# A change to a kernel

A Trainium2 kernel in Tile. Each change is traced through the code before it is run; then its result is given, and at the end why.

## The inputs

From the reference program:

~~~python
D_MODEL = 1024
BATCH = 1
SEQ = 512
DEPTH = 2
N_MIXERS = 2
N_NSA_LAYERS = (DEPTH + 1) // 2
N_HGRN_LAYERS = DEPTH // 2
NSA_HEADS = 16
NSA_KV_GROUPS = 4
NSA_GROUP_SIZE = NSA_HEADS // NSA_KV_GROUPS
NSA_HEAD_DIM = D_MODEL // NSA_HEADS
NSA_Q_DIM = NSA_HEADS * NSA_HEAD_DIM
NSA_KV_DIM = NSA_KV_GROUPS * NSA_HEAD_DIM
NSA_IN_DIM = NSA_Q_DIM + 6 * NSA_KV_DIM + 3 * NSA_HEADS
CMP_BLOCK = 32
CMP_STRIDE = 16
SEL_BLOCK = 64
N_SELECT = 8
WINDOW = 512
Q_BLOCK = 32
FORCED_SCORE = 1.0e4
REL_BUCKETS = 32
REL_MAX_DISTANCE = 1024
HGRN_EXPAND = 128
HGRN_HEADS = D_MODEL // HGRN_EXPAND
HGRN_KEY_DIM = HGRN_EXPAND
HGRN_VALUE_DIM = D_MODEL // HGRN_HEADS
HGRN_F_DIM = HGRN_HEADS * HGRN_KEY_DIM
HGRN_IN_DIM = 2 * HGRN_F_DIM + 2 * D_MODEL
HGRN_CHUNK = 32
MOE_GROUPS = 4
MOE_EXPERTS_PER_GROUP = 4
MOE_EXPERTS = MOE_GROUPS * MOE_EXPERTS_PER_GROUP
MOE_TOP_K = 2
MOE_FF = 512
MOE_ROW_BLOCK = 128
NORM_EPS = 1e-6
kernel_name = 'hybrid_nsa_hgrn2_hier_moe_adaln'
def setup_inputs(seed: int = 0) -> dict:
    key = jax.random.key(seed)
    ks = jax.random.split(key, 24)
    f32 = jnp.float32
    D = D_MODEL
    def nrm(k, shape, s):
        return jax.random.normal(k, shape, f32) * s
    return {
        'x': nrm(ks[0], (BATCH, SEQ, D), 1.0),
        'c': nrm(ks[1], (BATCH, D), 1.0),
        'ada_w': nrm(ks[2], (DEPTH, 2, D, 3 * D), 0.5 * D ** -0.5),
        'ada_b': nrm(ks[3], (DEPTH, 2, 3 * D), 0.01),
        'norm_g': 1.0 + nrm(ks[4], (DEPTH, 2, D), 0.01),
        'rel_bias': nrm(ks[5], (REL_BUCKETS, NSA_HEADS), 0.5),
        'nsa_w_in': nrm(ks[6], (N_NSA_LAYERS, D, NSA_IN_DIM), D ** -0.5),
        'nsa_q_gain': 1.0 + nrm(ks[7], (N_NSA_LAYERS, NSA_HEAD_DIM), 0.01),
        'nsa_k_gain': 1.0 + nrm(ks[8], (N_NSA_LAYERS, 3, NSA_HEAD_DIM), 0.01),
        'nsa_cmp_pe': nrm(ks[9], (N_NSA_LAYERS, 2, CMP_BLOCK, NSA_HEAD_DIM), 0.02),
        'nsa_cmp_w1': nrm(ks[10], (N_NSA_LAYERS, 2, CMP_BLOCK * NSA_HEAD_DIM, NSA_HEAD_DIM),
                          (CMP_BLOCK * NSA_HEAD_DIM) ** -0.5),
        'nsa_cmp_w2': nrm(ks[11], (N_NSA_LAYERS, 2, NSA_HEAD_DIM, NSA_HEAD_DIM), NSA_HEAD_DIM ** -0.5),
        'nsa_w_out': nrm(ks[12], (N_NSA_LAYERS, NSA_Q_DIM, D), NSA_Q_DIM ** -0.5),
        'hgrn_w_in': nrm(ks[13], (N_HGRN_LAYERS, D, HGRN_IN_DIM), D ** -0.5),
        'hgrn_lower_bounds': 1.0 + nrm(ks[14], (DEPTH, HGRN_F_DIM), 0.1),
        'hgrn_out_gain': 1.0 + nrm(ks[15], (N_HGRN_LAYERS, HGRN_VALUE_DIM), 0.01),
        'hgrn_w_out': nrm(ks[16], (N_HGRN_LAYERS, D, D), D ** -0.5),
        'moe_router_group': nrm(ks[17], (DEPTH, D, MOE_GROUPS), D ** -0.5),
        'moe_router_expert': nrm(ks[18], (DEPTH, D, MOE_EXPERTS), D ** -0.5),
        'moe_w1': nrm(ks[19], (DEPTH, MOE_EXPERTS, D, MOE_FF), D ** -0.5),
        'moe_w3': nrm(ks[20], (DEPTH, MOE_EXPERTS, D, MOE_FF), D ** -0.5),
        'moe_w2': nrm(ks[21], (DEPTH, MOE_EXPERTS, MOE_FF, D), MOE_FF ** -0.5),
    }
def setup_inputs(seed=0):
    import zlib
    import numpy as np
    out = dict(_drawn_inputs(seed))
    spreads = {}
    factors = {'ada_b': 3.454,
     'norm_g': 6.011,
     'nsa_q_gain': 8.0,
     'nsa_k_gain': 8.0,
     'nsa_cmp_pe': 8.0,
     'hgrn_lower_bounds': 8.0,
     'hgrn_out_gain': 8.0}
    for name, (base, spread) in spreads.items():
        noise = np.random.default_rng([zlib.crc32(name.encode()), seed]).standard_normal(out[name].shape)
        drawn = base * np.exp(spread * noise) if base else spread * noise
        out[name] = jnp.asarray(drawn.astype(out[name].dtype))
    for name, factor in factors.items():
        out[name] = (out[name] * factor).astype(out[name].dtype)
    return out
~~~

## The kernel

This version passes the check below. Parts that the changes do not touch are left out, as marked.

~~~python
import math
from contextlib import ExitStack
import concourse.bass as bass
import concourse.tile as tile
from concourse import mybir
from concourse.masks import make_identity
from concourse._compat import with_exitstack
F32 = mybir.dt.float32
F32R = mybir.dt.float32r
BF16 = mybir.dt.bfloat16
I32 = mybir.dt.int32
AF = mybir.ActivationFunctionType
ALU = mybir.AluOpType
AX = mybir.AxisListType
T = 512
D = 1024
NT = T // 128
NK = D // 128
# ... lines 19 to 31 left out
PINS = len(PINNED)
BEFORE = 2
HSTREAM = 1.25
HADA = 0.45
HPRIO = 600
MPRIO = 400
# ... lines 38 to 44 stand in the diff
ROWS = 1 + sum(CAPS)
SPILL = 1536
HG_RATIO = 1.3
PBUFS = 6
PSPLIT = 3
AHEAD = 2
LEAD = 44
TOGETHER = 4000
BLOCKS = {128: [(0, 64), (64, 64)], 96: [(0, 64), (64, 32)], 64: [(0, 64)]}
@with_exitstack
def kernel_body(ctx: ExitStack, tc: tile.TileContext, I, out, dbg=None, upto="all"):
    nc = tc.nc
    dbg = dbg or {}
    const = ctx.enter_context(tc.tile_pool(name="const", bufs=1))
    ring = ctx.enter_context(tc.tile_pool(name="ring", bufs=RING))
    small = ctx.enter_context(tc.tile_pool(name="small", bufs=4))
    dram = ctx.enter_context(tc.tile_pool(name="dram", bufs=1, space=bass.MemoryType.DRAM))
    psum = ctx.enter_context(tc.tile_pool(name="psum", bufs=1, space=bass.MemoryType.PSUM))
    def sb(name, side="left", bufs=1):
        return tc.tile_pool(name=name, bufs=bufs, side=side, reuse_waits="tile")
    def mm_ps(name):
        return psum.tile([128, 512], F32, tag="mm", bufs=3, name=name)
    def tp_ps(name):
        return psum.tile([128, 512], F32, tag="tp", bufs=3, name=name)
    def acc_ps(name):
        return psum.tile([128, 512], F32, tag="acc", bufs=2, name=name)
    def dump(name, ap, rows=slice(None)):
        if name in dbg:
            nc.sync.dma_start(out=dbg[name][rows], in_=ap)
    def load_w(src, pool=ring, eng=nc.sync):
        w = pool.tile([128, 8, 512], F32, tag="w", name="w")
        loads.append(eng.dma_start(out=w, in_=src))
# ... lines 77 to 79 left out
    yd = dram.tile([ROWS + SPILL, D], F32, name="yd")
    xnd = dram.tile([T, D], F32, name="xnd")
    ident = const.tile([128, 128], F32, name="ident")
# ... lines 83 to 87 left out
    def cs(name):
        a, n = CST[name]
        return cst[:, a:a + n]
# ... lines 91 to 94 left out
        nc.scalar.activation(dst, src, AF.Exp, scale=-1.0)
        nc.vector.tensor_scalar(dst, dst, 1.0, None, op0=ALU.add)
# ... lines 97 to 114 left out
    def edge(ins, other, sync=False):
        tc.add_manual_dep(ins.ins, other.ins.name,
                          mybir.DependencyInfo(mybir.DependencyClass.Sync if sync else mybir.DependencyClass.NoSync,
                                               mybir.DependencyReason.DATA), reason="side by side")
    def side_by_side(makes):
        first = last = makes[0]()
        for make in makes[1:]:
            with tc.high_priority(offset=TOGETHER):
                ins = make()
            edge(ins, last)
            last = ins
        return first
    mods = {}
# ... lines 128 to 130 left out
    def ada_parts(l, s):
        aw = I["ada_w"][l, s]
        mod = const.tile([128, 16], F32, name=f"mod{l}{s}")
        gg = const.tile([128, 2, 128], F32, name=f"gg{l}{s}")
        mods[l, s] = mod
# ... lines 136 to 144 left out
        def part(t, w):
# ... lines 146 to 155 left out
            row = small.tile([128, 128], F32, tag="adarow", bufs=2, name="adarow")
# ... lines 157 to 166 left out
    def in_turn(parts, ahead, wpool=ring):
        q = []
        for load, part in parts:
            q.append((part, load(wpool)))
            if len(q) > ahead:
                part, w = q.pop(0)
                yield from part(w)
        for part, w in q:
            yield from part(w)
    def gate_row(gg, t):
        ps = tp_ps("gate_ps")
# ... lines 178 to 189 left out
    def rms_rows(dst, src, n, order=None):
        ss = small.tile([128, 1], F32, tag="ss", name="ss")
        nc.scalar.activation(dst, src, AF.Square, accum_out=ss)
        nc.vector.tensor_scalar(ss, ss, 1.0 / n, EPS, op0=ALU.mult, op1=ALU.add)
        rs = small.tile([128, 1], F32, tag="rs", name="rs")
        normed.append(nc.gpsimd.tensor_tensor(rs, ss, mhalf, op=ALU.pow))
# ... lines 196 to 202 left out
    def norm_T(pool, work, mod, load, before=None):
        hi = pool.tile([128, NK, T], F32R, name="hThi")
        lo = pool.tile([128, NK, T], F32R, name="hTlo")
        xn = work.tile([128, NT, D], F32, name="xn")
        for t in range(NT):
            rms_rows(xn[:, t], load(work, t), D)
        blocks = [(half, k) for half in range(2) for k in range(0, NK, 2)]
        if before:
            blocks = [(half, k) for q in (0, 4) for half in range(2) for k in (q, q + 2)]
        for i, (half, k) in enumerate(blocks):
            if before and i % 4 == 0:
                before(i // 4)
            c = slice(256 * half, 256 * half + 256)
            tp = tp_ps("h_tp")
            for i in range(4):
                j, t = divmod(i, 2)
                nc.tensor.transpose(tp[:, 128 * i:128 * i + 128],
                                    xn[:, 2 * half + t, 128 * (k + j):128 * (k + j) + 128], ident)
            hf = work.tile([128, 2, 256], F32, tag="hf", bufs=3, name="hf")
            for j in range(2):
                a, m = tp[:, 256 * j:256 * j + 256], k + j
                nc.scalar.activation(hi[:, m, c], a, AF.Identity, bias=mod[:, m:m + 1], scale=mod[:, 8 + m:9 + m])
                nc.vector.tensor_scalar(hf[:, j], a, mod[:, 8 + m:9 + m], mod[:, m:m + 1], op0=ALU.mult, op1=ALU.add)
            eng = nc.gpsimd if k % 4 else nc.vector
            eng.tensor_sub(lo[:, k:k + 2, c], hf, hi[:, k:k + 2, c].bitcast(F32))
        return hi, lo
    def run(g):
        for _ in g:
# ... lines 231 to 236 left out
        for _ in main:
# ... lines 238 to 252 left out
    def proj_stream(pool, h, tiles, ws=None, last=None):
# ... lines 254 to 260 left out
        late = None
        for n, (_, pieces) in enumerate(tiles):
            nxt = []
            w = tiles[n + 1][0]() if n + 1 < len(tiles) else None
            for p, (kind, i, done) in enumerate(pieces):
# ... lines 266 to 283 left out
                late = done(ps)
# ... lines 285 to 289 left out
    def out_proj(wp, ot, wts, scale=None):
# ... lines 291 to 310 left out
        pool, gate_b, src, xs, consume = yield
        late = None
        for nh in range(2):
            nxt = []
            cs = slice(512 * nh, 512 * nh + 512)
            for t in range(NT) if nh == 0 else range(NT - 1, -1, -1):
# ... lines 317 to 325 left out
                for k in range(begun, NK):
# ... lines 327 to 329 left out
                    if late and k == LATE:
                        late()
                        late = None
# ... lines 333 to 335 left out
                if nh == 1:
                    late = consume(t, xs[t])
# ... lines 338 to 347 left out
    def nsa_heads(l, load, win, m, st, ada0, fill):
# ... lines 349 to 363 left out
        with sb("first") as wk, sb("adaw", bufs=2) as aw:
            ada0 = [ada0[i] for i in (0, 2, 1, 3)]
            xs = {t: load(wk, t) for t in range(NT)}
            early = [ada0[i][0](p) for i, p in enumerate((ring, aw, aw, ring))]
# ... lines 368 to 431 left out
        def half_tiles(half, qkv, wk):
            kT, V, qT, qhl = qkv
            def kv_done(t, ps):
# ... lines 435 to 437 left out
                def late():
# ... lines 439 to 448 left out
            def q_done(t, ps):
# ... lines 450 to 453 left out
                def late():
# ... lines 455 to 544 left out
        ot = wts = None
        last = []
        for half in range(2):
            with sb("qkv") as qp:
# ... lines 549 to 551 left out
                with sb("proj") as wk:
                    if half == 0:
                        with sb("cmp") as cp:
# ... lines 555 to 562 left out
                            w2 = cp.tile([128, 128], F32, name="cw2")
# ... lines 564 to 592 left out
                    m.otp = m.left.enter_context(sb("ot", side="right"))
                    ot = m.otp.tile([128, 8, T], F32, tag="w", name="ot")
                with sb("attn0") as av, sb("attn") as at:
                    n = (len(fill) + 1) // 2 if half == 0 else len(fill)
                    part = [fill.pop(0) for _ in range(n)]
# ... lines 598 to 601 left out
    def attend(at, av, half, qkv, kcT, vcp, G, tabd, ot, other, todo, last):
        kT, V, qT, _ = qkv
# ... lines 604 to 658 left out
        def scores(pair, br, last=None):
# ... lines 660 to 736 left out
        fronts = [scores(*u, last if u == units[0] else None) for u in units]
# ... lines 738 to 746 left out
        def advance(n):
            nonlocal done
            for _ in range(n - done):
                next(front, None)
            done = max(n, done)
        advance(steps[0])
        for i, u in enumerate(units):
            for k, _ in enumerate(values(*u)):
# ... lines 755 to 758 left out
    def hgrn(l, m0, st0, fill):
        win = I["hgrn_w_in"][0]
        with ExitStack() as st:
            pool = st.enter_context(sb("hgrn"))
            wsp = st.enter_context(sb("hsplit"))
            with sb("hfirst") as wk:
# ... lines 765 to 771 stand in the diff
            outer = ExitStack()
            m = Moe(l, outer.enter_context(sb("moe", side="right")))
            m.begin(nc.scalar)
            m.stack = outer
            m.under, m.x = m0.under, m0.x
            m.otp = m.left.enter_context(sb("hot", side="right"))
            ot = m.otp.tile([128, 8, T], F32, tag="w", name="ot")
# ... lines 779 to 782 left out
            def streamed():
                st.close()
                got.append(out_begin(wst, ot, out_weights(I["hgrn_w_out"][0]), gain))
            with sb("hwork", side="right") as wk:
                hgrn_heads(h, win, m0, ot, wk, wsp, ws0, lbc, fill, streamed)
# ... lines 788 to 793 left out
    def hgrn_load(win, c0, c1, eng=nc.sync):
        w = ring.tile([128, 8, 512], F32, tag="w", name="w")
        for i, c in enumerate((c0, c1)):
            eng.dma_start(out=w[:, :, 256 * i:256 * i + 256],
# ... lines 798 to 803 left out
        tp = tp_ps("lb_ps")
# ... lines 805 to 818 left out
    def hgrn_heads(h, win, m0, ot, wk, wsp, ws0, lbc, fill, streamed):
        parts = [{} for _ in range(4)]
# ... lines 821 to 834 left out
        def vg_done(s, t, ps):
            if t == 0:
                for n in "vg":
                    parts[s][n] = wk.tile([128, NT, 256], F32, tag=n + "S", bufs=2, name=n + "S")
# ... lines 839 to 847 left out
        tiles = []
# ... lines 849 to 890 left out
        for i, _ in enumerate(merge(heads(), ada, HADA)):
# ... lines 892 to 949 left out
    def hgrn_rest(wk, box, d, j, hd, ot):
# ... lines 951 to 984 left out
        on = wk.tile([128, NT, 128], F32, tag="on", bufs=1, name="on")
        po4 = po.rearrange("p (t d) -> p t d", t=NT)
        nc.scalar.activation(on, po4, AF.Square)
        ss = small.tile([128, 8], F32, tag="ss8", name="ss8")
        nc.vector.tensor_reduce(out=ss[:, 0:NT], in_=on, op=ALU.add, axis=AX.X)
        nc.vector.tensor_scalar(ss[:, 0:NT], ss[:, 0:NT], 1.0 / 128, EPS, op0=ALU.mult, op1=ALU.add)
        rs = small.tile([128, 8], F32, tag="rs8", name="rs8")
        nc.gpsimd.tensor_tensor(rs[:, 0:NT], ss[:, 0:NT], mhalf.to_broadcast([128, NT]), op=ALU.pow)
        yield
        yield
        nc.vector.tensor_mul(on, po4, rs[:, 0:NT, None].to_broadcast([128, NT, 128]))
        nc.vector.tensor_mul(on, on, gS[:, :, 128 * j:128 * j + 128])
        yield
        tp = tp_ps("ho_tp")
        for t in range(NT):
            nc.tensor.transpose(tp[:, 128 * t:128 * t + 128], on[:, t], ident)
        nc.scalar.activation(ot[:, hd], tp, AF.Copy)
        yield
    class Moe:
        def __init__(self, l, pool):
# ... lines 1005 to 1007 left out
            self.mod = mods[l, 1]
            self.wr = pool.tile([128, NK, 20], F32, name="wr")
            self.L = pool.tile([128, NT, 20], F32, name="logits")
            self.loaded = []
            self.loads = [(part, p) for p in range(16) for part in range(3)]
            self.in_order, self.last = False, None
        def begin(self, eng):
            l = self.l
# ... lines 1016 to 1027 stand in the diff
            self.brow = self.pool.tile([128, 20], F32, name="brow")
            nc.vector.tensor_copy(self.brow, ps[:, 0:20])
            pp = tp_ps("mp_ps")
            for i in range(4):
                for g in range(4):
                    nc.tensor.matmul(pp[32 * g:32 * g + 32, 4 * i:4 * i + 4], ident[:, i::4], self.mod[:, g::4],
# ... lines 1034 to 1037 left out
        def load(self, n, pool, eng=nc.sync):
            for _ in range(n):
                if not self.loads:
                    return
                part, p = self.loads.pop(0)
                if p >= PINS and part == 0:
# ... lines 1044 to 1046 left out
                e = slice(PINNED[p], PINNED[p] + 1) if p < PINS else bass.ds(self.eid, 1)
                w = pool.tile([128, 8, 512], F32, tag="w", name="w")
                self.load_part(w, part, e, eng)
                self.loaded.append(w)
        def load_part(self, w, part, e, eng):
            if part < 2:
                for i, name in enumerate(("moe_w1", "moe_w3")):
                    eng.dma_start(out=w[:, 4 * i:4 * i + 4].rearrange("p k n -> p (k n)"),
                                  in_=I[name][self.l, e, 512 * part:512 * part + 512]
# ... lines 1056 to 1059 left out
        def tokens(self, t, xs):
            l = self.l
            r = slice(128 * t, 128 * t + 128)
            xn = self.work.tile([128, D], F32, tag="rows", bufs=2, name="xn")
            rs = rms_rows(xn, xs, D, spread)
            self.kept = nc.scalar.dma_start(out=xnd[r], in_=xn)
            def late():
                xt = self.work.tile([128, NK, 128], F32, tag="rowsT", bufs=2, name="xt")
                for j in range(2):
                    tp = tp_ps("xt_tp")
                    for i in range(4):
                        k = 4 * j + i
                        nc.tensor.transpose(tp[:, 128 * i:128 * i + 128], xs[:, 128 * k:128 * k + 128], ident)
# ... lines 1073 to 1075 left out
                    else:
                        nc.scalar.activation(xt[:, 4 * j:4 * j + 4], src, AF.Copy)
                ps = acc_ps("lg_ps")
                for k in range(NK):
                    nc.tensor.matmul(ps[:, 0:20], xt[:, k], self.wra[:, k], start=(k == 0), stop=(k == NK - 1))
                nc.vector.scalar_tensor_tensor(self.L[:, t], ps[:, 0:20], rs, self.brow, op0=ALU.mult, op1=ALU.add)
            return late
        def first_max(self, src, tag):
# ... lines 1084 to 1088 left out
            nc.vector.tensor_tensor(oh, src, m[:, :, None].to_broadcast(b), op=ALU.is_equal)
            nc.vector.tensor_mul(oh, oh, cs("desc")[:, None, :].to_broadcast(b))
            s = pool.tile([128, NT], F32, name="s_" + tag)
            nc.vector.tensor_reduce(out=s, in_=oh, op=ALU.max, axis=AX.X)
            nc.vector.tensor_tensor(oh, oh, s[:, :, None].to_broadcast(b), op=ALU.is_equal)
            return oh, m
        def route(self):
            L = self.L
# ... lines 1097 to 1103 stand in the diff
            with sb("route") as rp:
                self.route_in(rp, L)
        def route_in(self, pool, L):
            self.rp = pool
            lg = L[:, :, 0:4]
            ohg, mg = self.first_max(lg, "g")
            pr = pool.tile([128, NT, 4, 4], F32, name="pr")
            nc.vector.tensor_mul(pr, L[:, :, 4:20].rearrange("p t (g j) -> p t j g", g=4),
                                 ohg[:, :, None, :].to_broadcast([128, NT, 4, 4]))
            le = pool.tile([128, NT, 4], F32, name="le")
            nc.vector.tensor_reduce(out=le.rearrange("p t j -> p (t j)"), in_=pr.rearrange("p t j g -> p (t j) g"),
                                    op=ALU.add, axis=AX.X)
            oh1, m1 = self.first_max(le, "1")
            l2 = pool.tile([128, NT, 4], F32, name="l2")
            nc.vector.scalar_tensor_tensor(l2, oh1, NEG, le, op0=ALU.mult, op1=ALU.add)
            oh2, m2 = self.first_max(l2, "2")
            E = []
            for k, oh in enumerate((oh1, oh2)):
                e = pool.tile([128, NT, 16], F32, name=f"E{k}")
                nc.vector.tensor_mul(e.rearrange("p t (g j) -> p t g j", g=4),
                                     ohg[:, :, :, None].to_broadcast([128, NT, 4, 4]),
                                     oh[:, :, None, :].to_broadcast([128, NT, 4, 4]))
                E.append(e)
# ... lines 1127 to 1144 left out
                nc.vector.tensor_tensor(rh, cs("iota")[:, None, :].to_broadcast([128, NT, 128]),
                                        rk[:, :, None].to_broadcast([128, NT, 128]), op=ALU.is_equal)
                nc.vector.tensor_scalar(self.VL[k][:, :, 0], E[k], cs("tok")[:, 0:1], None, op0=ALU.mult)
                nc.vector.tensor_mul(self.VL[k][:, :, 1], E[k], cs("iota")[:, 0:4, None].to_broadcast([128, NT, 16]))
# ... lines 1149 to 1152 left out
            nc.vector.tensor_sub(eg, lg, mg[:, :, None].to_broadcast([128, NT, 4]))
            nc.scalar.activation(eg, eg, AF.Exp)
            pw = pool.tile([128, NT], F32, name="pw")
            nc.vector.tensor_reduce(out=pw, in_=eg, op=ALU.add, axis=AX.X)
            v2 = pool.tile([128, NT], F32, name="v2")
            nc.vector.tensor_sub(v2, m2, m1)
            nc.scalar.activation(v2, v2, AF.Exp)
            den = pool.tile([128, NT], F32, name="den")
            nc.vector.tensor_scalar(den, v2, 1.0, None, op0=ALU.add)
            nc.vector.tensor_mul(pw, pw, den)
            nc.vector.reciprocal(pw, pw)
            nc.vector.tensor_mul(v2, pw, v2)
            cap, off = self.eoff[:, 0], self.eoff[:, 1]
            base = self.overfull(pool)
            rows = []
            for k in range(2):
                def of(src, tag):
                    tmp = pool.tile([128, NT, 16], F32, tag="rtmp", bufs=2, name="rtmp")
                    nc.vector.tensor_mul(tmp, E[k], src[:, None, :].to_broadcast([128, NT, 16]))
                    v = pool.tile([128, NT], F32, tag=tag, bufs=2, name=tag)
                    nc.vector.tensor_reduce(out=v, in_=tmp, op=ALU.add, axis=AX.X)
                    return v
                rk, over = self.rank[k], pool.tile([128, NT], F32, tag="over", bufs=2, name="over")
                row, spill = of(off, "row"), of(base, "spill")
                nc.vector.tensor_sub(rk, rk, of(cap, "tcap"))
                nc.vector.tensor_scalar(over, rk, 0.0, None, op0=ALU.is_ge)
                nc.vector.tensor_sub(spill, spill, row)
                nc.vector.tensor_mul(spill, spill, over)
# ... lines 1181 to 1200 stand in the diff
            b = [128, 16, 16]
            pm = pool.tile(b, F32, name="pm")
            nc.vector.tensor_tensor(pm, key[:, None, :].to_broadcast(b), key[:, :, None].to_broadcast(b), op=ALU.is_gt)
            pos = pool.tile([128, 16], F32, name="pos")
            nc.vector.tensor_reduce(out=pos, in_=pm, op=ALU.add, axis=AX.X)
            nc.vector.tensor_tensor(pm, pos[:, :, None].to_broadcast(b),
                                    cs("nth")[:, None, :].to_broadcast(b), op=ALU.is_equal)
            def moved(dst, src, by):
                tmp = pool.tile(b, F32, tag="pmtmp", bufs=2, name="pmtmp")
                nc.vector.tensor_mul(tmp, pm if by == "expert" else pm.rearrange("p e q -> p q e"),
                                     src[:, None, :].to_broadcast(b))
                nc.vector.tensor_reduce(out=dst, in_=tmp, op=ALU.add, axis=AX.X)
            v = pool.tile([128, 2, 16], F32, name="pmv")
            moved(v[:, 0], cs("iota")[:, 0:16], "position")
# ... lines 1215 to 1217 left out
            moved(self.eoff[:, 0], cs("cap"), "expert")
            moved(self.eoff[:, 1], cs("off"), "expert")
            nc.vector.tensor_add(self.eoff[:, 1], self.eoff[:, 1], self.eoff[:, 0])
        def slots(self, R, gidx):
# ... lines 1222 to 1226 left out
            part = small.tile([128, 16], F32, tag="tgp", bufs=2, name="tgp")
            nc.vector.tensor_copy(part, tg[:, 0:16])
            nc.vector.scalar_tensor_tensor(part, tg[:, 16:32], 128.0, part, op0=ALU.mult, op1=ALU.add)
            nc.vector.tensor_copy(gidx, part)
# ... lines 1231 to 1247 left out
        def pe(self, ins):
            if self.in_order:
                if self.last is not None:
                    edge(ins, self.last)
                self.last = ins
        def gather(self, gidx, rows):
            hg = self.work.tile([128, D], F32, tag="rows", bufs=3, name="hg")
            self.gathered = nc.gpsimd.indirect_dma_start(
                out=hg[0:rows], out_offset=None, in_=xnd[:, :],
                in_offset=bass.IndirectOffsetOnAxis(ap=gidx[0:rows], axis=0))
            return hg
        def transposed(self, hg, rows):
            hgt = self.work.tile([128, NK, 128], F32, tag="rowsT", bufs=2, name="hgt")
            for j in range(2):
                tp = tp_ps("hg_tp")
                for i in range(4):
                    k = 4 * j + i
                    self.pe(nc.tensor.transpose(tp[:, rows * i:rows * i + rows], hg[0:rows, 128 * k:128 * k + 128],
                                                ident[0:rows, 0:rows]))
                for i in range(4):
                    k = 4 * j + i
                    o, a = hgt[:, k, 0:rows], tp[:, rows * i:rows * i + rows]
                    if k % 2:
                        nc.scalar.activation(o, a, AF.Identity, bias=self.modp[:, k:k + 1], scale=self.modp[:, 8 + k:9 + k])
                    else:
                        nc.vector.tensor_scalar(o, a, self.modp[:, 8 + k:9 + k], self.modp[:, k:k + 1],
                                                op0=ALU.mult, op1=ALU.add)
            return hgt
# ... lines 1276 to 1282 stand in the diff
                w = 8 * m
                cols = [(x, c) for x in (0, 4) for c in range(0, 512, w)]
                for i in range(4):
                    k = 4 * half + i
                    for j, (x, c) in enumerate(cols):
                        self.pe(nc.tensor.matmul(ps[m * j:m * j + m, :w], hgt[:, k, r:r + m], ws[half][:, x + i, c:c + w],
                                                 start=(k == 0), stop=(k == NK - 1)))
            n = len(blocks)
# ... lines 1291 to 1293 left out
                product(0, b)
            if n == 1:
                product(1, 0)
            yield
            if n > 1:
                for b in range(n):
# ... lines 1300 to 1311 stand in the diff
                self.pe(nc.tensor.transpose(tp[:, rows * f:rows * f + rows], gt[0:rows, 128 * f:128 * f + 128],
                                            ident[0:rows, 0:rows]))
# ... lines 1314 to 1320 stand in the diff
                ps = acc_ps("y_ps")
                for f in range(4):
                    for j in range(128 // m):
                        self.pe(nc.tensor.matmul(ps[m * j:m * j + m, :w], gT[:, f, r:r + m],
# ... lines 1325 to 1332 stand in the diff
                with tc.issue_after(self.gathered.ins):
                    self.load(1, self.pools[i % len(self.pools)], nc.gpsimd if i < FIRST else nc.sync)
                i += 1
            return self.loaded[3 * e:3 * e + 3]
        def experts(self):
            S = {}
            self.in_order = True
            def step(name, p, f):
                if 0 <= p < 16:
                    S[name, p] = f(p)
            def steps(i):
                step("hg", i + 4, lambda p: self.gather(self.slot_tokens(p), CAPS[p]))
# ... lines 1345 to 1374 stand in the diff
            gT = self.hidden_T(g, 128)
            self.store(gT, ws[2], yd[bass.ds(row, 128)], BLOCKS[128])
        def rest_weights(self, pool, e):
            ws = [pool.tile([128, 8, 512], F32, name=f"o{part}") for part in range(3)]
            for part, w in enumerate(ws):
                self.load_part(w, part, bass.ds(e, 1), nc.sync)
            return ws
        def rest_table(self, pool, p):
            R = []
            for k in range(2):
                rh = pool.tile([128, NT, 128], BF16, tag="oR", bufs=2, name="oR")
                for t in range(NT):
                    nc.vector.tensor_scalar(rh[:, t], cs("iota"), 128.0 * p, self.rank[k][:, t:t + 1],
                                            op0=ALU.add, op1=ALU.is_equal)
                R.append(rh)
            self.slots(R, self.tab[:, p])
        def overfull(self, pool):
# ... lines 1392 to 1394 left out
            self.ovi = self.pool.tile([128, 50], I32, name="ovi")
            full, over, a, b, val, base = (fl[:, i] for i in range(6))
            row = cs("iota")[:, 0:16]
            nc.vector.tensor_sub(over, self.count, self.eoff[:, 0])
            nc.vector.tensor_scalar(over, over, 0.0, None, op0=ALU.max)
            nc.vector.tensor_scalar(full, over, 0.0, None, op0=ALU.is_gt)
            nc.vector.tensor_reduce(out=info[:, 48:49], in_=full, op=ALU.add, axis=AX.X)
# ... lines 1402 to 1412 left out
            nc.vector.tensor_tensor(eq, before(full)[:, None, :].to_broadcast([128, 16, 16]),
                                    row[:, :, None].to_broadcast([128, 16, 16]), op=ALU.is_equal)
            for i, src in enumerate((row, over, base)):
                nc.vector.tensor_mul(val, full, src)
                tmp = pool.tile([128, 16, 16], F32, tag="ovtmp", bufs=1, name="ovtmp")
                nc.vector.tensor_mul(tmp, eq, val[:, None, :].to_broadcast([128, 16, 16]))
                nc.vector.tensor_reduce(out=info[:, 16 * i:16 * i + 16], in_=tmp, op=ALU.add, axis=AX.X)
            nc.vector.tensor_copy(self.ovi, info)
            return base
        def overflow(self):
            l, ovi = self.l, self.ovi
            n = nc.values_load(ovi[0:1, 48:49], min_val=0, max_val=15)
            with tc.If(n > 0):
                self.tab = self.pool.tile([128, 4, 16], I32, name="tab")
                with sb("ovt") as pool:
                    self.rest_table(pool, 0)
                    with tc.If(nc.values_load(ovi[0:1, 49:50], min_val=0, max_val=T) > 128):
                        for p in range(1, 4):
                            self.rest_table(pool, p)
                with sb("ovw") as wp:
                    with tc.For_i(0, n, 1) as i:
                        e = nc.values_load(ovi[0:1, bass.ds(i, 1)], min_val=0, max_val=15)
                        c = nc.values_load(ovi[0:1, bass.ds(i + 16, 1)], min_val=0, max_val=T)
                        r = nc.values_load(ovi[0:1, bass.ds(i + 32, 1)], min_val=ROWS, max_val=ROWS + 2 * T)
                        ws = self.rest_weights(wp, e)
                        def block(p):
                            gi = wp.tile([128, 1], I32, tag="ogi", bufs=2, name="ogi")
                            nc.vector.tensor_copy(gi, self.tab[:, p, bass.ds(e, 1)])
                            self.rest(gi, r + 128 * p, ws)
                        block(0)
                        with tc.If(c > 128):
# ... lines 1444 to 1452 stand in the diff
        with ExitStack() as st:
            wpool = st.enter_context(sb("moew", bufs=RINGB - 1))
            m.pools = [m.early] * EARLY + [ring] * 2 + [wpool] * (RINGB - 1) + [m.otp]
            m.load(1, wpool)
            with tc.issue_after(m.kept.ins):
                m.load(BEFORE - 1, wpool, nc.scalar)
            m.work = st.enter_context(sb("mexp"))
            m.route()
            m.outs = st.enter_context(sb("mouts"))
            m.experts()
        m.left.close()
        with sb("mrest") as work:
            m.work = m.outs = work
# ... lines 1466 to 1468 left out
    def mix_out(l, m, ot, wts, src, front=None):
        if src is not None:
            xp = m.under.enter_context(sb("mx"))
            m.x = [xp.tile([128, D], F32, name=f"x{t}") for t in range(NT)]
        m.early = m.left.enter_context(sb("moew0", side="right", bufs=EARLY))
        m.load(EARLY, m.early)
        with ExitStack() as st:
            rest = front(st) if front else out_begin(st, ot, wts)
            wk = st.enter_context(sb("mixo"))
            m.work = wk
# ... lines 1479 to 1482 left out
    def out_begin(st, ot, wts, scale=None):
        g = out_proj(st.enter_context(sb("mixw")), ot, wts, scale)
        next(g)
        return g
    def gather_rows(y, rows, row, t):
        return nc.gpsimd.indirect_dma_start(out=y, out_offset=None, in_=rows,
# ... lines 1489 to 1499 stand in the diff
    combine = {(l, k): (const.tile([128, NT], F32, name=f"cw{l}{k}"), const.tile([128, NT], I32, name=f"cr{l}{k}"))
               for l in range(2) for k in range(2)}
    def load_x(work, t):
        xs = work.tile([128, D], F32, tag="xs", bufs=4, name="xs")
        nc.sync.dma_start(out=xs, in_=x_in[128 * t:128 * t + 128])
        return xs
    with ExitStack() as st:
        m0 = Moe(0, st.enter_context(sb("moe", side="right")))
        nsa(0, load_x, x_in, m0, first, fill)
        moe(0, m0)
# ... lines 1510 to 1519 stand in the diff
               ("tri", 128)):
    CST[_n] = (CST_N, _w)
    CST_N += _w
def _shape_consts():
    import numpy as np
    c = np.zeros((128, CST_N), np.float32)
# ... lines 1526 to 1530 left out
    put("iota", p)
# ... lines 1532 to 1539 left out
    put("cap", CAPS)
    put("off", OFFS)
# ... lines 1542 to 1573 left out
~~~

## The check

Each version is built for the chip and then run in the instruction-level simulator with its race detector on. The run must end, and the outputs must be finite and agree with the reference within bounds. A version can fail by a data race, a semaphore race, a deadlock, NaN or inf, wrong values, a read of memory that it has not written, or a refusal by the build. The simulator fills memory that was never written with NaN and refuses most reads of bytes that still belong to an earlier tile. Tile gives a tile its slot at its first write; tiles of one tag take their slots in the order in which the code first writes them, while other ready work may be reordered; a deadlock over slots is found when the kernel is built. The race detector takes semaphore waits and drains, with what follows from them, as order. Queue order serves between TensorE's matmuls and transposes, except in the row-tile case below; on another engine it does not order a compute instruction's write after an earlier compute instruction's read, whatever the distance. It also counts as data races, when nothing orders them, two engines on one PSUM bank and 32-partition quadrant, reads included; two matmuls from different row tiles of one tiling mode into one bank and quadrant; and two Pool instructions in which different Q7 cores both read or both write the same 16 partitions, the cores being counted from each operand's start partition. A wait on an engine's compute instruction covers its earlier compute instructions. Most reads of SBUF or PSUM bytes last written under another tensor's name are refused, padding included.

## Change 1, to the kernel above

~~~diff
--- before.py
+++ after.py
@@ -38,7 +38,7 @@
 LATE = 7
 OB = 2
 FIRST = 8
-LASTS = 13
+DIRECT = 14
 CAPS = [96] * 3 + [128] + [96] * 6 + [64] * 6
 OFFS = [1 + sum(CAPS[:i]) for i in range(16)]
 BY_CAP = list(range(PINS)) + sorted(range(PINS, 16), key=lambda p: -CAPS[p])
@@ -765,7 +765,7 @@
                 w = hgrn_load(win, 2048, 3072)
                 lbc = bounds(pool, wk)
                 ws0 = [split_k(wsp, w, k) for k in range(NK)]
-                h = norm_T(pool, wk, mods[l, 0], lambda work, t: moe_out(work, m0, t))
+                h = norm_T(pool, wk, mods[l, 0], lambda work, t: m0.x[t])
                 for t in range(NT):
                     dump("x2", m0.x[t], slice(128 * t, 128 * t + 128))
             st0.close()
@@ -1016,12 +1016,12 @@
             for c, name in ((slice(0, 4), "moe_router_group"), (slice(4, 20), "moe_router_expert")):
                 eng.dma_start(out=self.wr[:, :, c], in_=I[name][l].rearrange("(k p) n -> p k n", p=128))
         def prepare(self):
-            self.wra = self.pool.tile([128, NK, 20], F32, name="wra")
-            nc.vector.tensor_mul(self.wra, self.wr, self.mod[:, 8:16, None].to_broadcast([128, NK, 20]))
             ps = tp_ps("br_ps")
-            prod = small.tile([128, 20, NK], F32, tag="brp", bufs=1, name="brp")
+            prod = self.work.tile([128, 20, NK], F32, name="brp")
             nc.vector.tensor_mul(prod, self.wr.rearrange("p k n -> p n k"),
                                  self.mod[:, None, 0:NK].to_broadcast([128, 20, NK]))
+            self.wra = self.wr
+            nc.vector.tensor_mul(self.wra, self.wr, self.mod[:, 8:16, None].to_broadcast([128, NK, 20]))
             part = small.tile([128, 20], F32, tag="brs", bufs=1, name="brs")
             nc.vector.tensor_reduce(out=part, in_=prod, op=ALU.add, axis=AX.X)
             nc.tensor.matmul(ps[:, 0:20], onef.to_broadcast([128, 128]), part, start=True, stop=True)
@@ -1097,7 +1097,8 @@
             self.count = self.pool.tile([128, 16], F32, name="count")
             self.gidx = [self.pool.tile([128, 16], I32, name="gidx" + n) for n in "ep"]
             self.ids = self.pool.tile([128, 16], I32, name="ids")
-            self.beyond = self.pool.tile([128, NT], I32, name="beyond")
+            self.beyond = self.pool.tile([128, 2, NT], I32, name="beyond")
+            self.place = self.pool.tile([128, 2, NT], F32, name="place")
             self.eoff = self.pool.tile([128, 2, 16], F32, name="eoff")
             self.rank = [self.pool.tile([128, NT], F32, name=f"rank{k}") for k in range(2)]
             self.VL = [self.pool.tile([128, NT, 2, 16], BF16, name=f"VL{k}") for k in range(2)]
@@ -1181,20 +1182,12 @@
                 nc.vector.tensor_add(row, row, spill)
                 nc.vector.tensor_add(row, row, rk)
                 rows.append(row)
-            lt = pool.tile([128, 2, NT], F32, name="lt")
-            nc.vector.tensor_tensor(lt[:, 0], rows[0], rows[1], op=ALU.is_lt)
-            nc.vector.tensor_tensor(lt[:, 1], rows[0], rows[1], op=ALU.is_gt)
-            for k in range(2):
-                w = combine[self.l, k][0]
-                part = pool.tile([128, NT], F32, tag="wpart", bufs=2, name="wpart")
-                nc.vector.tensor_mul(w, lt[:, k], pw)
-                nc.vector.tensor_mul(part, lt[:, 1 - k], v2)
-                nc.vector.tensor_add(w, w, part)
-            nc.vector.tensor_tensor(combine[self.l, 1][1], rows[0], rows[1], op=ALU.max)
-            one = pool.tile([128, NT], F32, name="one")
-            nc.vector.tensor_tensor(one, rows[0], rows[1], op=ALU.min)
-            for dst, op in ((combine[self.l, 0][1], ALU.is_lt), (self.beyond, ALU.is_ge)):
-                nc.vector.scalar_tensor_tensor(dst, one, float(ROWS), one, op0=op, op1=ALU.mult)
+            for k, row in enumerate(rows):
+                w, early = combine[self.l, k]
+                nc.vector.tensor_copy(w, (pw, v2)[k])
+                nc.vector.scalar_tensor_tensor(early, row, float(OFFS[DIRECT]), row, op0=ALU.is_lt, op1=ALU.mult)
+                nc.vector.scalar_tensor_tensor(self.beyond[:, k], row, float(ROWS), row, op0=ALU.is_ge, op1=ALU.mult)
+                nc.vector.tensor_scalar(self.place[:, k], row, -float(OFFS[DIRECT]), None, op0=ALU.add)
         def order(self, pool, tok):
             key = pool.tile([128, 16], F32, name="key")
             nc.vector.scalar_tensor_tensor(key, self.count, 16.0, cs("pin"), op0=ALU.mult, op1=ALU.add)
@@ -1276,7 +1269,6 @@
         def hidden(self, hgt, ws, blocks):
             pool = self.outs
             gt = pool.tile([128, 512], F32, tag="g", bufs=1, name="g")
-            go = pool.tile([128, 512], F32, tag="go", bufs=1, name="go")
             pss = [mm_ps("h_ps") for _ in blocks]
             def product(half, b):
                 (r, m), ps = blocks[b], pss[b]
@@ -1300,12 +1292,12 @@
                     product(1, b)
             for (r, m), ps in zip(blocks, pss):
                 w = 8 * m
-                nc.scalar.activation(gt[r:r + 64, :w], ps[0:64, :w], AF.Silu)
                 for j in range(512 // w):
-                    nc.vector.tensor_mul(go[r:r + m].rearrange("q (f p) -> q p f", f=4)[:, 2 * m * j:2 * m * j + 2 * m],
-                                         ps[64 + m * j:64 + m * j + m, :w].rearrange("q (p f) -> q p f", f=4),
-                                         gt[r + m * j:r + m * j + m, :w].rearrange("q (p f) -> q p f", f=4))
-            yield go
+                    o = gt[r:r + m].rearrange("q (f p) -> q f p", f=4)[:, :, 2 * m * j:2 * m * j + 2 * m]
+                    a, b = (ps[x:x + m, :w].rearrange("q (p f) -> q f p", f=4) for x in (m * j, 64 + m * j))
+                    nc.scalar.activation(o, a, AF.Silu)
+                    nc.vector.tensor_mul(o, b, o)
+            yield gt
         def hidden_T(self, gt, rows):
             tp = tp_ps("g_tp")
             for f in range(4):
@@ -1314,7 +1306,7 @@
             gT = self.outs.tile([128, 4, 128], F32, tag="gT", bufs=1, name="gT")
             nc.scalar.activation(gT[:, :, 0:rows], tp[:, 0:4 * rows].rearrange("p (f q) -> p f q", f=4), AF.Copy)
             return gT
-        def store(self, gT, w2, dst, blocks, eng=nc.scalar):
+        def store(self, gT, w2, dst, blocks):
             w2v = w2.rearrange("p k n -> p (k n)").rearrange("p (f n) -> p f n", f=4)
             for r, m in reversed(blocks):
                 w = 8 * m
@@ -1325,8 +1317,36 @@
                                                  w2v[:, f, w * j:w * j + w], start=(f == 0), stop=(f == 3)))
                 y = self.outs.tile([128, 512], F32, tag="y", bufs=2, name="y")[:, :w]
                 self.stored = nc.vector.tensor_mul(y, ps[:, :w], self.gate_of[m])
-                for j in range(128 // m):
-                    eng.dma_start(out=dst[r:r + m, w * j:w * j + w], in_=y[m * j:m * j + m])
+                for j in range(128 // m if dst is not None else 0):
+                    nc.scalar.dma_start(out=dst[r:r + m, w * j:w * j + w], in_=y[m * j:m * j + m])
+            return y
+        def shares(self):
+            self.share = []
+            for e in range(2):
+                b = [128, NT, 2, 64]
+                parts = [self.outs.tile([128, 512], F32, tag="y", bufs=2, name="y")
+                         .rearrange("p (t u s) -> p t u s", t=NT, u=2) for _ in range(2)]
+                for k, part in enumerate(parts):
+                    nc.vector.tensor_tensor(part, cs("iota")[:, None, None, 64 * e:64 * e + 64].to_broadcast(b),
+                                            self.place[:, k, :, None, None].to_broadcast(b), op=ALU.is_equal)
+                    nc.vector.tensor_mul(part, part, combine[self.l, k][0][:, :, None, None].to_broadcast(b))
+                nc.vector.tensor_add(parts[0], parts[0], parts[1])
+                tp = tp_ps("sh_tp")
+                for t in range(NT):
+                    self.pe(nc.tensor.transpose(tp[:, 128 * t:128 * t + 128],
+                                                parts[0][:, t].rearrange("p u s -> p (u s)"), ident))
+                sh = self.outs.tile([128, T], F32, name=f"share{e}")
+                nc.scalar.activation(sh, tp, AF.Copy)
+                self.share.append(sh)
+        def direct(self, y, e):
+            for t in range(NT):
+                pss = mm_ps("di_ps"), tp_ps("di_ps")
+                for j, ps in enumerate(pss):
+                    r = slice(64 * j, 64 * j + 64)
+                    self.pe(nc.tensor.matmul(ps, self.share[e][r, 128 * t:128 * t + 128], y[r], start=True, stop=True))
+                for j, ps in enumerate(pss):
+                    xs = self.x[t][:, 512 * j:512 * j + 512]
+                    nc.vector.tensor_add(xs, xs, ps)
         def weights(self, e):
             i = len(self.loaded)
             while i < 3 * e + 3:
@@ -1345,30 +1365,37 @@
                 step("w", i + 4, self.weights)
                 step("h", i + 1, lambda p: self.hidden(S.pop(("hgt", p)), S["w", p], BLOCKS[CAPS[p]]))
                 h = S.pop(("h", i + 1), None)
-                if h:
+                late = i + 1 >= DIRECT
+                if h and not late:
                     next(h)
                 step("gT", i, lambda p: self.hidden_T(S.pop(("g", p)), CAPS[p]))
                 step("hgt", i + 2, lambda p: self.transposed(S.pop(("hg", p)), CAPS[p]))
-                if h:
+                if h and not late:
                     next(h)
                 step("y", i, lambda p: self.store(S.pop(("gT", p)), S.pop(("w", p))[2],
-                                                  yd[OFFS[p]:OFFS[p] + CAPS[p]], BLOCKS[CAPS[p]],
-                                                  nc.sync if p >= LASTS else nc.scalar))
+                                                  yd[OFFS[p]:OFFS[p] + CAPS[p]] if p < DIRECT else None, BLOCKS[CAPS[p]]))
+                if i >= DIRECT:
+                    self.direct(S["y", i], i - DIRECT)
                 if h:
-                    S["g", i + 1] = next(h)
+                    *_, S["g", i + 1] = h
             with tc.high_priority(offset=MPRIO):
                 for i in range(-4, 0):
                     steps(i)
             for i in range(0, 16):
                 steps(i)
-                if i == 14:
-                    ys = self.early.tile([128, 8, 512], F32, tag="w", name="ys").rearrange("p k n -> p (k n)")
-                    ys = [ys[:, D * t:D * t + D] for t in range(NT)]
+                if i == 4:
+                    self.shares()
+                if i == DIRECT - 1:
+                    ys = [self.pools[5].tile([128, 8, 512], F32, tag="w", name="ys").rearrange("p k n -> p (k n)")
+                          for _ in range(2)]
                     for t in range(NT):
-                        gather_rows(ys[t], yd[0:OFFS[15]], combine[self.l, 0][1], t)
-            with tc.issue_after(self.stored.ins):
-                for t in range(NT):
-                    add_rows(self.x[t], ys[t], combine[self.l, 0][0], t)
+                        for k in range(2):
+                            gather_rows(ys[k][:, D * t:D * t + D], yd[0:OFFS[DIRECT]], combine[self.l, k][1], t)
+                if i == DIRECT:
+                    with tc.issue_after(self.stored.ins):
+                        for t in range(NT):
+                            for k in range(2):
+                                add_rows(self.x[t], ys[k][:, D * t:D * t + D], combine[self.l, k][0], t)
             self.in_order = False
         def rest(self, gidx, row, ws):
             *_, g = self.hidden(self.transposed(self.gather(gidx, 128), 128), ws, BLOCKS[128])
@@ -1444,9 +1471,10 @@
                             for p in range(1, 4):
                                 block(p)
                 for t in range(NT):
-                    y = self.work.tile([128, D], F32, tag="rows", bufs=3, name="hg")
-                    gather_rows(y, yd[:, :], self.beyond, t)
-                    add_rows(self.x[t], y, combine[l, 0][0], t)
+                    for k in range(2):
+                        y = self.work.tile([128, D], F32, tag="rows", bufs=3, name="hg")
+                        gather_rows(y, yd[:, :], self.beyond[:, k], t)
+                        add_rows(self.x[t], y, combine[l, k][0], t)
     def moe(l, m):
         for t in range(NT):
             dump(f"x{2 * l + 1}", m.x[t], slice(128 * t, 128 * t + 128))
@@ -1489,11 +1517,6 @@
                                             in_offset=bass.IndirectOffsetOnAxis(ap=row[:, t:t + 1], axis=0))
     def add_rows(x, y, w, t):
         nc.vector.scalar_tensor_tensor(x, y, w[:, t:t + 1], x, op0=ALU.mult, op1=ALU.add)
-    def moe_out(pool, m, t):
-        y = pool.tile([128, D], F32, tag="yk", bufs=NT, name="yk")
-        m.gathered = gather_rows(y, yd[:, :], combine[m.l, 1][1], t)
-        add_rows(m.x[t], y, combine[m.l, 1][0], t)
-        return m.x[t]
     ada = {(l, s): ada_parts(l, s) for l in range(2) for s in range(2)}
     first = ada[0, 0][0:4]
     fill = ada[0, 0][4:6] + ada[0, 1] + ada[1, 0][0:4]
@@ -1510,10 +1533,8 @@
         m1 = hgrn(1, m0, st, ada[1, 0][4:6] + ada[1, 1])
     with m1.stack, m1.under:
         moe(1, m1)
-        with sb("last") as work:
-            for t in range(NT):
-                xs = moe_out(work, m1, t)
-                nc.sync.dma_start(out=out.rearrange("o t d -> (o t) d")[128 * t:128 * t + 128], in_=xs)
+        for t in range(NT):
+            nc.sync.dma_start(out=out.rearrange("o t d -> (o t) d")[128 * t:128 * t + 128], in_=m1.x[t])
 CST = {}
 CST_N = 0
 for _n, _w in (("desc", 4), ("iota", 128), ("tok", 4), ("hmask", 192), ("blk", 4), ("pin", 16), ("cap", 16), ("off", 16), ("nth", 16),
~~~

### Trace

1. Inventory, in diff order.
 - `LASTS` goes; `DIRECT = 14` arrives.
 - `norm_T` of layer 1 loads `m0.x[t]`; `moe_out` is removed.
 - `prepare`: `brp` moves to `self.work`, and `wra` becomes `wr`, scaled in place.
 - `route`: `beyond` becomes [128,2,NT] and `place` is new; the row sort is replaced by per-k values.
 - `hidden`: `go` is removed; Silu and the product go into `gt`.
 - `store`: `dst` may be None, and `y` is returned.
 - `shares` and `direct` are new: tag `y`, one `tp` bank per share, and `mm`+`tp` banks per token tile.
 - `steps`: late `hidden` for positions 14 and 15; gathers after step 13 into two `w` tiles of `self.pools[5]`.
 - `overflow`: two gathers per t. The output DMA reads `m1.x[t]`.

2. Constants. `CAPS` sums to 288+128+576+384 = 1376, so ROWS = 1377. OFFS[14] = 1+288+128+576+256 = 1249 and OFFS[15] = 1313. Positions 14 and 15 both have cap 64, so BLOCKS gives `[(0, 64)]` and `w` = 512.

3. Does every routed row land exactly once? A row below 1249 goes to `early`. Rows 1249..1376 give `place` 0..127. Rows from 1377 go to `beyond`. For spilled rows `place` is at least 128, and for early rows it is negative; neither equals an `iota` in 0..127. An excluded row becomes index 0 through the multiply, the convention that the old `early` and `beyond` also used. The code that fills row 0 is left out. The three ranges partition the rows.

4. Weights: `(pw, v2)[k]` pairs with `E[k]`. `pw` is the reciprocal of sum times (1+exp(m2−m1)), and `v2` is that times the exponential, so first and second choice match `rows[0]` and `rows[1]`. The removed `lt` only matched the weights to a sort by row. Both `row` tiles stay live under bufs=2, which suffices.

5. `prepare` in place. `prod` reads `wr` first, then `tensor_mul(self.wra, self.wr, ...)` overwrites it with the same access pattern, so each element depends on itself only. Both are Vector instructions, and the later write is a tracked WAR. The old operand is used nowhere else in print. `self.work` must exist at the call; `m.work = wk` is printed in `mix_out`, but the call to `prepare` is in left-out lines. Undecided here, with nothing printed against it.

6. `hidden`, m=64: cols are (0,0),(4,0), so ps[0:64] is the w1 product and ps[64:128] the w3 product. One j: `o` is gt[0:64] as [64,4,128], and `a`, `b` have the same shape. For m=32 (r=64 of a 96 block), w=256: w1 lies in ps[0:32] and ps[32:64], w3 in ps[64:96] and ps[96:128]. j=0 writes p 0..63 and j=1 p 64..127. With both blocks rows 0..95 are complete for `gt[0:rows, ...]`. The ordering f-outer, p-inner equals the old `go`.

7. Legality there: `tensor_mul(o, b, o)` has one PSUM and one SBUF input. The PSUM page of the Trainium skill allows one PSUM tensor input to a VectorE instruction, so it fits. Could Silu j=1 collide with the product j=0? Silu reads quadrant 1 while the product reads quadrant 2 of that bank, and Tile also serializes two engines on one bank. No conflict. `gt` has one slot; the next Silu comes after `hidden_T(i)` in code, and the slot release waits for those transposes.

8. Generator protocol. Up to i=12 two `next(h)` run, then `*_, S["g", i + 1] = h` takes the final `gt`. At i=13 `h` for position 14 is untouched until `store(13)`, then runs whole. At i=14 `direct(14)` precedes `hidden(15)`. At i=15 `h` is None. Live `rowsT` at i=13: hgt14 and hgt15, which is two of two slots, since hgt13 was consumed in step 12. Fits.

9. `shares`, e=0: `parts` occupy both `y` slots after step 4's stores drain. [128,4,2,64] is 512 floats. The broadcasts have three free dims, as the `E` product already has. The add merges k=0 and k=1. The transpose of [128 tokens, (u s)] puts slot s at partitions s and 64+s, columns 128t... e=1 takes its `y` slots after the add and transposes of e=0; the `pe` chain runs in the same order, so no cycle. `tp` is fully written by four transposes before the copy.

10. `direct`: `y` holds output columns 512j..512j+511 at partitions 64j..64j+63, all 128 written by `ps[:, :w]`. The matmul with lhsT `share[e][64j:64j+64, 128t:...]` and rhs `y[r]` gives [128,512], one bank. Are the two row tiles in one bank? j=0 goes to `mm`, j=1 to `tp`, so never in one tile. Earlier K=64 transposes in a `tp` slot, at rows 0..63, were read by ScalarE or VectorE before release, so the j=1 write waits on a reader that itself waited on TensorE. Ordered. Empty slots of `share` are 0; their `y` comes from gathered rows, presumably finite token rows, with the slot table partly left out.

11. Slots in `mm`: four tiles per `direct` over three slots, each freed by its `tensor_add`. No unfinished `hidden` holds `mm` then, because of `late`.

12. `ys`: two tiles of `self.pools[5]`. Could both need one slot? EARLY, RING and RINGB are left out, so which pool index 5 is cannot be shown. All 48 loads are traced by i=11. In the worst multi-slot case the slots wait on weights of position 15, freed by `store(15)`. That store needs no `x`; only `direct(15)`'s adds wait on `add_rows`, and they come later. So the chain gather, add, direct(15) has no cycle, provided the pool has two slots.

13. Gathers read `yd[0:OFFS[DIRECT]]`, indices at most 1248, after the traced stores of 0..13; Tile orders DRAM too. Rows 1249..1376 are never written in either layer, but no index names them: `beyond` is 0 or at least 1377. The `overflow` rows come from its own stores.

14. Removed pieces. `m.gathered` was set in `moe_out`, but `gather` still sets it on each Moe. The final output DMA is inside `with m1.stack, m1.under`, so `x` is alive. Layer 1 reads `m0.x` while `m.under` passes on. `LASTS` has no other printed use.

15. Space: `mouts` loses `go` (2 KiB) and gains two shares (4 KiB). `wra` and the constant-pool `brp`, 640 bytes each, are given back, so growth is under 1 KiB. No total can be formed.

16. Weighing. Index ranges, layouts and weights close on arithmetic. The remaining doubts rest on unseen lines: the pool at index 5 and the place of `prepare`. The riskiest new access is the second row tile's matmul into a `tp` bank; it closes at `pss = mm_ps("di_ps"), tp_ps("di_ps")` with the `tensor_add` reads. The forecast is a pass.

Verdict before the run: it passes the check (chance of passing: 84 in 100).

### Result

The version passed the check. It also gave the right result on a Trainium2 chip.

## Why change 1 passed

A near version deadlocked:

~~~text
DeadlockException: Deadlock detected!
Tile hg_5810 (needed by I-5813, InstTensorTensor from kernel.py::1330) is waiting for a slot of tag 'rows' of pool 'mexp' (bufs=3); all of that tag's slots are held by hg_5535, hg_5667, hg_5809.
Tile w_5688 (needed by I-5689, InstDMACopy from kernel.py::1058) is waiting for a slot of tag 'w' (without tag= or offset=, a tile's tag is its name) of pool 'ot' (bufs=1); all of that tag's slots are held by w_5290.
If the tiles on a line above must be live at the same time, raise bufs= for their tag or give some of them another tag.
  line 1591, in kernel: with _tile.TileContext(nc) as tc:
~~~

From that version to this one:

~~~diff
--- before.py
+++ after.py
@@ -1325,5 +1325,5 @@
             for e in range(2):
                 b = [128, NT, 2, 64]
-                parts = [self.work.tile([128, D], F32, tag="rows", bufs=3, name="hg")[:, 0:512]
+                parts = [self.outs.tile([128, 512], F32, tag="y", bufs=2, name="y")
                          .rearrange("p (t u s) -> p t u s", t=NT, u=2) for _ in range(2)]
                 for k, part in enumerate(parts):
~~~

The place where the near version broke is the pair of scratch tiles in `shares`. It runs after `steps(4)`, when `gather` has been traced through position 8 and `transposed` only through position 6. Positions 7 and 8 therefore still hold two of the three `rows` slots.

The near version took both `parts` from `rows`. Its message fits: line 1330, counted from the diff's hunk header, is the `tensor_tensor` that first writes `part`, so `hg_5810` is `parts[1]` and `hg_5809`, created just before it, is `parts[0]`. The other two holders, `hg_5535` and `hg_5667`, are then the gathers of 7 and 8. A slot frees only after `transposed(7)`. With `self.in_order` set, `edge(ins, self.last)` puts that behind the transposes in `shares`, which need `parts[1]`: a cycle. The wait of `w_5688` on `w_5290` in `ot` is likely the same stall seen in the weight loads.

The passing version writes `self.outs.tile([128, 512], F32, tag="y", bufs=2, name="y")`. Both `y` slots were last used by stores traced earlier, so nothing that must follow `shares` holds them; the pair for `e` = 1 waits only on work of `e` = 0. The rule comes from the code (`pe`, slot counts) and the message.

The trace in hindsight. The forecast was right. Step 9 decided it: it places both `parts` in the two `y` slots, freed by earlier stores, and finds no cycle through the `pe` chain. It did not weigh the `rows` slots, which the near version shows to be the trap.

Step 15 is false where it says "the constant-pool `brp`": the old tile came from `small`. Its 640 bytes recount correctly. The growth it counts is 768 bytes (2048 − 1280); `beyond` and `place`, which it leaves out, add 48 before padding, still under 1 KiB. It also leaves out that `brp` now takes its 640 bytes in `self.work`.

Steps 5, 12 and 15 rested on left-out lines: the call of `prepare`, the pool at index 5, and the space total. The pass settles that these build and run in this version; the chip run gave the right result too.

To carry over. When added code takes scratch tiles from a slot tag in a software pipeline with forced TensorE order, count which tiles of that tag are still live at that point. Check that the instructions freeing them are not ordered behind the new code.
